# A change to a kernel

A Trainium2 kernel in raw Bass. Each change is traced through the code before it is run; then its result is given, and at the end why.

## The inputs

From the reference program:

~~~python
D_MODEL = 1024
BATCH = 1
SEQ = 1024
DEPTH = 2
GRID_W = 64
CTX_LEN = 256
N_MIXERS = 3
N_MOD = 6
EPS = 1e-6
F32 = jnp.float32
GLA_HEADS = 4
GLA_DK = D_MODEL // 2
GLA_DV = D_MODEL
GLA_HK = GLA_DK // GLA_HEADS
GLA_HV = GLA_DV // GLA_HEADS
GLA_GATE_RANK = 16
GLA_TAU = 16.0
GLA_CHUNK = 64
GLA_IN = 2 * GLA_DK + 2 * GLA_DV
MLA_HEADS = 8
MLA_NOPE = 128
MLA_ROPE = 64
MLA_QK = MLA_NOPE + MLA_ROPE
MLA_V = 128
MLA_Q_RANK = 256
MLA_KV_RANK = 128
MLA_IN = MLA_Q_RANK + MLA_KV_RANK + MLA_ROPE
MLA_QBLOCK = 128
ROPE_THETA = 10000.0
SSM_INNER = 2 * D_MODEL
SSM_HEADDIM = 64
SSM_HEADS = SSM_INNER // SSM_HEADDIM
SSM_STATE = 128
SSM_GROUPS = 4
SSM_CONV = 3
SSM_CHUNK = 64
SSM_BC = SSM_GROUPS * SSM_STATE
SSM_XBC = SSM_INNER + 2 * SSM_BC
SSM_IN = SSM_INNER + SSM_XBC + 2 * SSM_HEADS
FFN_HIDDEN = 2816
FFN_CONV = 3
N_GLA = len(range(0, DEPTH, N_MIXERS))
N_MLA = len(range(1, DEPTH, N_MIXERS))
N_SSM = len(range(2, DEPTH, N_MIXERS))
~~~

The reference program's inputs, by name, type and shape:

~~~text
x: float32 [1, 1024, 1024]
c: float32 [1, 1024]
ctx: float32 [1, 256, 1024]
c_ctx: float32 [1024]
ada_w: float32 [2, 1024, 6144]
ada_b: float32 [2, 6144]
norm_mix_w: float32 [2, 1024]
norm_ffn_w: float32 [2, 1024]
ffn_w_up: float32 [2, 1024, 5632]
ffn_conv_w: float32 [2, 3, 5632]
ffn_conv_b: float32 [2, 5632]
ffn_w_down: float32 [2, 2816, 1024]
gla_w_in: float32 [1, 1024, 3072]
gla_w_g1: float32 [1, 2, 1024, 16]
gla_w_g2: float32 [1, 2, 16, 512]
gla_b_g: float32 [1, 2, 512]
gla_norm_w: float32 [1, 256]
gla_w_out: float32 [1, 1024, 1024]
mla_w_in: float32 [1, 1024, 448]
mla_q_a_norm: float32 [1, 256]
mla_w_uq: float32 [1, 256, 1536]
mla_kv_a_norm: float32 [1, 128]
mla_w_ukv: float32 [1, 128, 2048]
mla_q_norm: float32 [1, 192]
mla_k_norm: float32 [1, 192]
mla_w_out: float32 [1, 1024, 1024]
ssm_w_in: float32 [0, 1024, 5184]
ssm_conv_w: float32 [0, 3, 3072]
ssm_conv_b: float32 [0, 3072]
ssm_dt_bias: float32 [0, 2, 32]
ssm_a_log: float32 [0, 2, 32]
ssm_d: float32 [0, 32]
ssm_norm_w: float32 [0, 2048]
ssm_w_out: float32 [0, 2048, 1024]
~~~

## The kernel

This version passes the check below. Parts that the changes do not touch are left out, as marked.

~~~python
import itertools
from contextlib import ExitStack, contextmanager
import numpy as np
import concourse.bass as bass
from concourse import mybir
F32 = mybir.dt.float32
F32R = mybir.dt.float32r
ACT = mybir.ActivationFunctionType
ALU = mybir.AluOpType
AX = mybir.AxisListType
P = 128
D = 1024
KD = D // P
CTX, SEQ = 256, 1024
T = CTX + SEQ
NT = T // P
EPS = 1e-6
BANK = 512
KB = 1024
GH, GDK, GDV = 4, 128, 256
# ... lines 21 to 27 left out
PICKS = 1 + LEVELS - COARSE + 1
# ... lines 29 to 37 left out
BOTH_SEQ = ((0, CTX, 1), (CTX, T, 0))
# ... lines 39 to 44 left out
    def __init__(self, nc, ctx):
        self.nc, self.ctx, self.n = nc, ctx, 0
        self.stage_sems = []
        self.ps = ctx.enter_context(nc.psum_tensor("ps", [P, 8, BANK], F32))
        self.psf = self.ps[:, :, :].rearrange("p b n -> p (b n)")
        self.total = self.at("squares_total", 218, [P, T])
    def at(self, name, kb, shape, dt=F32):
        self.n += 1
        return self.nc.alloc_sbuf_tensor_at(f"{name}_{self.n}", shape, dt, offset=int(kb * KB))
    def sem(self, name):
        self.n += 1
        self.stage_sems.append(self.nc.alloc_semaphore(name=f"{name}_{self.n}"))
        return self.stage_sems[-1]
# ... lines 58 to 64 left out
    def sems(self, *names):
        return [self.sem(n) for n in names]
# ... lines 67 to 69 left out
    def __init__(self, c, adaw_d):
        self.c, self.adaw_d = c, adaw_d
        c.mod = c.at("mod", 17, [P, 96, 2])
        c.normw = c.at("normw", 17.75, [P, 4, KD])
        c.ones = c.at("ones", 18, [P, P])
        c.ident = c.at("ident", 18.5, [P, P])
        c.eps = c.at("eps", 19, [P, 1])
        c.q_scale = c.at("q_scale", 20.5, [P, 2 * GH])
        self.cond = c.at("cond", 91, [P, 2, D])
        self.bias = c.at("adab", 99, [P, 96])
# ... lines 80 to 84 left out
        raw = c.at("adaw_first", 101, [P, self.FIRST, D])
        junk = c.at("adaw_product", 211, [P, 2, D])
        column = c.at("cond_column", 219, [P, KD, 2])
        bias_in, cond_in, column_in, consts_in, cond_set, column_set, multiplied, mod_set, eps_set = c.sems(
            "adab_in", "cond_in", "column_in", "consts_in", "cond_set", "column_set", "mod_multiplied", "mod_set",
            "eps_set")
        x_in = [c.sem(f"x_in{k}") for k in range(KD)]
        w_in = [c.sem(f"adaw_in{n}") for n in range(self.FIRST)]
        on_pe = len(self.ON_PE)
        sums = c.psf[:, 4 * BANK:4 * BANK + 2 * on_pe].rearrange("p (n j) -> p n j", j=2)
        @block.sync
        def _(sp):
            sp.dma_start(self.cond[:, :, :], cond_d.broadcast_to([P, 2, D])).then_inc(cond_in, 16)
            sp.dma_start(column[:, :, :], column_d).then_inc(column_in, 16)
            sp.dma_start(self.bias[:, :], adab_d).then_inc(bias_in, 16)
            for n in range(self.FIRST):
                source = turned_d[self.ON_PE.index(n)] if n in self.ON_PE else self.adaw_d[n]
                sp.dma_start(raw[:, n, :], source).then_inc(w_in[n], 16)
        @block.scalar
        def _(act):
            for k in range(KD):
                act.dma_start(x[:, k, :], x_d[:, k, :]).then_inc(x_in[k], 16)
                if k == 0:
                    for dst, src in ((c.ones[:, :], ones_d[0]), (c.normw[:, :, :], normw_d),
                                     (c.ident[:, :], ones_d[1])):
                        act.dma_start(dst, src).then_inc(consts_in, 16)
            act.wait_ge(cond_in, 16)
            act.activation(self.cond[:, :, :], self.cond[:, :, :], ACT.Silu).then_inc(cond_set, 1)
            act.wait_ge(column_in, 16)
            act.activation(column[:, :, :], column[:, :, :], ACT.Silu).then_inc(column_set, 1)
# ... lines 115 to 149 left out
    def later(self, block, blocks, conds, slots, kb, junk, tiles, opened=None):
        c = self.c
        raw = c.at("adaw_ring", kb, [P, slots, D])
        w_in = [c.sem(f"adaw_ring{s}") for s in range(slots)]
        mod_set = c.sem("mod_set")
        ends = list(itertools.accumulate(len(conds(n)) for n in blocks))
        def load(sp, tile):
            if tile == 0 and opened is not None:
                sp.wait_ge(*opened)
            for i in range(tile * len(blocks) // tiles, (tile + 1) * len(blocks) // tiles):
                if i >= slots:
                    sp.wait_ge(mod_set, ends[i - slots])
                sp.dma_start(raw[:, i % slots, :], self.adaw_d[blocks[i]]).then_inc(w_in[i % slots], 16)
        @block.vector
        def _(dve):
            done = 0
            for i, n in enumerate(blocks):
                dve.wait_ge(w_in[i % slots], 16 * (i // slots + 1))
                for j in conds(n):
                    if done:
                        dve.wait_ge(mod_set, done)
                    self.dot(dve, raw[:, i % slots, :], n, j, junk).then_inc(mod_set, 1)
                    done += 1
        return load, (mod_set, ends[-1])
def normalise(c, block, layer, which, x, h_hi, h_lo, kb, first, seqs, total=None, x_in=None, consts_in=None,
# ... lines 175 to 181 left out
        total = c.at("total", kb + 20, [P, T])
    rstd = c.at("rstd", kb + 25, [P, T])
    gain = c.at("gain", 20.75, [P, KD, 2])
    gain_set, squared, added, summed, logged, rstd_set, scaled, hi_set, low_first, lo_set = c.sems(
        "gain_set", "squared", "added", "summed", "logged", "rstd_set", "scaled", "hi_set", "low_first",
        "lo_set")
# ... lines 188 to 192 left out
    def root(a, b):
        return rstd[:, a:b] if b <= CTX else latent_rstd[:, a - CTX:b - CTX]
# ... lines 195 to 221 left out
    def _(dve):
# ... lines 223 to 234 left out
        def scale(k):
            if k >= 3:
                dve.wait_ge(lo_set, k - 2)
                if ns > 1:
                    dve.wait_ge(low_first, k - 2)
            for a, b, j in seqs:
                dve.scalar_tensor_tensor(wide[:, k % 3, a:b], x[:, k, a:b], gain[:, k, j:j + 1], root(a, b),
                                         ALU.mult, ALU.mult).then_inc(scaled, 1)
# ... lines 243 to 245 left out
        for k in range(KD):
            if k + 1 < KD:
                scale(k + 1)
            for q, (a, b, j) in enumerate(seqs):
                dve.wait_ge(hi_set, ns * k + q + 1)
                low = dve.scalar_tensor_tensor(h_lo[:, k, a:b], wide[:, k % 3, a:b], c.mod[:, base + k, j:j + 1],
# ... lines 252 to 254 left out
    def _(pe):
        if x_in is not None:
            pe.wait_ge(consts_in, 48)
            for k in range(KD):
                pe.wait_ge(squared, k + 1)
# ... lines 260 to 265 left out
        if summing:
            pe.wait_ge(added, KD)
        for t, m in groups:
            mm = pe.matmul(c.psf[:, pad + t - first:pad + t - first + m], c.ones[:, :], total[:, t:t + m],
# ... lines 270 to 277 stand in the diff
    w_in, hi_set, split = c.sems("placed_in", "placed_hi_set", "placed_split")
    @block.sync
    def _(sp):
        sp.wait_ge(*freed)
        sp.dma_start(raw[:, :, :, :], w_d[0:2].rearrange("s p k n -> p s k n")).then_inc(w_in, 16)
    @block.gpsimd
    def _(pool):
        pool.wait_ge(w_in, 16)
        for s in range(2):
            pool.tensor_scalar(w_hi[:, s, :, :], raw[:, s, :, :], 1.0, 1.0, ALU.mult, ALU.mult
                               ).then_inc(hi_set, 1)
            pool.wait_ge(hi_set, s + 1)
            pool.tensor_tensor(w_lo[:, s, :, :], raw[:, s, :, :], w_hi[:, s, :, :].bitcast(F32),
# ... lines 291 to 298 stand in the diff
    copied = [c.sem(f"copied{s}") for s in range(2)]
    spilled = c.sem("spilled")
    span = slice(groups[0][0], T)
    w_in = [c.sem(f"w_in{s}") for s in range(2)]
    n, pad = sum(m for _, m in groups), lead(groups)
    @block.sync
    def _(sp):
        if load_more is not None:
            for m in range(tiles):
                sp.wait_ge(split, m + 1)
                sp.dma_start(raw[:, m % 2, :, :], w_d[m]).then_inc(w_in[m % 2], 16)
                if m:
# ... lines 311 to 317 stand in the diff
        if beside is not None and on == "scalar":
            sp.dma_start(*beside).then_inc(copied[0], 16)
            sp.wait_ge(copied[0], 16)
# ... lines 321 to 326 stand in the diff
                pool.wait_ge(done, i * 2 + s + 1)
                pool.nop(nofuse=True)
                pool.tensor_scalar(w_hi[:, s, :, :], raw[:, s, :, :], 1.0, 1.0, ALU.mult,
                                   ALU.mult).then_inc(hi_set, 1)
                pool.wait_ge(hi_set, i * 2 + (s + 1 - 2 * have))
                pool.tensor_tensor(w_lo[:, s, :, :], raw[:, s, :, :],
                                   w_hi[:, s, :, :].bitcast(F32), ALU.subtract).then_inc(split, 1)
    @block.tensor
    def _(pe):
        pe.sem_inc(done, 2)
# ... lines 337 to 350 left out
        if tokens is not None:
            turn, finished, value = tokens
# ... lines 353 to 436 left out
    raw = c.at("wg1", kb, [P, KD, 64])
    w_hi = c.at("wg1_hi", kb + 2, [P, KD, 64], F32R)
    w_lo = c.at("wg1_lo", kb + 4, [P, KD, 64], F32R)
    w_in, hi_set, split = c.sems("wg1_in", "wg1_hi_set", "wg1_split")
    @block.scalar
    def _(act):
        act.dma_start(raw[:, :, :], wg1_d).then_inc(w_in, 16)
    @block.gpsimd
    def _(pool):
        pool.wait_ge(w_in, 16)
        pool.tensor_scalar(w_hi[:, :, :], raw[:, :, :], 1.0, 1.0, ALU.mult, ALU.mult).then_inc(hi_set, 1)
        pool.wait_ge(hi_set, 1)
        pool.tensor_tensor(w_lo[:, :, :], raw[:, :, :], w_hi[:, :, :].bitcast(F32),
                           ALU.subtract).then_inc(split, 1)
    return w_hi, w_lo, split
def gla_low_rank(c, block, weights, h_hi, h_lo, g1, psum_read):
    w_hi, w_lo, split = weights
    pad = lead(ALL)
    done, ones_set, read = c.sems("g1_done", "g1_ones", "g1_read")
    @block.gpsimd
    def _(pool):
        pool.memset(g1[:, :], 1.0).then_inc(ones_set, 1)
    @block.tensor
    def _(pe):
        pe.wait_ge(split, 1)
        pe.wait_ge(*psum_read)
        for t, m in ALL:
            for k in range(KD):
                for a, b in split_passes(w_hi, w_lo, h_hi, h_lo):
                    mm = pe.matmul(c.psf[0:64, pad + t:pad + t + m], a[:, k, :], b[:, k, t:t + m],
                                   start=(k == 0 and a is w_hi and b is h_hi),
                                   stop=(k == KD - 1 and a is w_lo))
        mm.then_inc(done, 1)
    @block.scalar
    def _(act):
        act.wait_ge(done, 1)
        act.wait_ge(ones_set, 1)
        for q in (0, 32):
            act.activation(g1[q:q + RANK, :], c.psf[q:q + RANK, pad:pad + T], ACT.Copy).then_inc(read, 1)
def first_value_weights(c, block, wvr_d, w_read, ring_read):
    W = 256
    raw = c.at("wvr_raw", 61, [P, 2, KD, W])
    w_hi = c.at("wvr_hi", 181, [P, 2, KD, W], F32R)
    w_lo = c.at("wvr_lo", 197, [P, 2, KD, W], F32R)
    w_in, hi_set, split = c.sems("wvr0_in", "wvr0_hi_set", "wvr0_split")
    @block.sync
    def _(sp):
        sp.wait_ge(*w_read)
        sp.dma_start(raw[:, 0, :, :], wvr_d[0]).then_inc(w_in, 16)
    @block.gpsimd
    def _(pool):
        pool.wait_ge(w_in, 16)
        pool.wait_ge(*ring_read)
        pool.tensor_scalar(w_hi[:, 0, :, :], raw[:, 0, :, :], 1.0, 1.0, ALU.mult, ALU.mult).then_inc(hi_set, 1)
        pool.wait_ge(hi_set, 1)
        pool.tensor_tensor(w_lo[:, 0, :, :], raw[:, 0, :, :], w_hi[:, 0, :, :].bitcast(F32),
                           ALU.subtract).then_inc(split, 1)
    return raw, w_hi, w_lo
class ScanGates:
    def __init__(self, c):
        W = GH * GDK
        self.tree_raw = c.at("tree_raw", 71, [P, 2 * NBLK * P])
        self.tree = c.at("tree", 61, [P, 2, NBLK * P], F32R)
        self.lg_hi = c.at("lg_hi", 181, [P, 2, W], F32R)
        self.lg_lo = c.at("lg_lo", 185, [P, 2, W], F32R)
        self.x = c.at("gate", 197, [P, W])
        self.lg = c.at("lg", 199, [P, W])
        self.w2 = c.at("w2", 201, [64, W])
        self.g1s = c.at("g1_chunk", 19.25, [64, P])
def gla_values(c, wvr_d, vr_d, h_hi, h_lo, modulate, weights, gates, g1, w2_d, tree_d):
    nc, W, RING = c.nc, 256, 5
    tiles = 2 * D // W
    raw, w_hi, w_lo = weights
    out = c.at("vr_out", 218, [P, RING, W])
    hi_set, split, done, read, small, tree_set = c.sems("wvr_hi_set", "wvr_split", "vr_done", "vr_read", "w2_in",
                                                        "tree_set")
    w_in = [c.sem(f"wvr_in{s}") for s in range(2)]
    stored = [c.sem(f"vr_stored{q}") for q in range(RING)]
    g1_copied, gate_done, gate_read, neg_set, exp_set, log_set, lg_set, lgh_set, lg_split = c.sems(
        "g1_copied", "gate_done", "gate_read", "neg_set", "exp_set", "log_set", "lg_set", "lgh_set", "lg_split")
# ... lines 517 to 521 left out
    with c.stage() as block:
        load_more, modulated = modulate.later(block, range(48, 96), lambda n: (0, 1) if n < 64 else (0,), 3, 77,
                                              c.psf[:, 6 * BANK:8 * BANK], tiles)
# ... lines 525 to 585 left out
        def _(act):
# ... lines 587 to 628 left out
            for q in range(RING):
                act.wait_ge(stored[q], (2 * NT // RING * (tiles // 2) + 1) * 16)
        @block.vector
        def _(dve):
            for d in range(2):
# ... lines 634 to 638 left out
                dve.wait_ge(log_set, d + 1)
                dve.scalar_tensor_tensor(gates.lg[:, :], gates.x[:, :], 0.0, gates.lg[:, :], ALU.min,
                                         ALU.subtract).then_inc(lg_set, 1)
# ... lines 642 to 648 stand in the diff
    state = c.at("state", 157, [P, U, GDV])
    e = c.at("decay", 165, [P, 2, NBLK * P])
    w2 = c.at("w2", 175, [64, GH * GDK])
    decayed_log = c.at("gate_log", 177, [P, GH * GDK])
    att = c.at("att", 205, [P, 2, 2, P])
    kt = c.at("k_turned", 179, [P, 2, P])
# ... lines 655 to 660 stand in the diff
        "w2_in", "mask_in", "v_first", "v_rest", "g1_copied", "gate_done", "abs_set", "exp_set", "log_set", "lg_set",
        "lgh_set", "lg_split", "e_done", "e_set", "q_set", "fade_set", "k_set", "tree_done", "turned", "kt_set",
        "cleared", "picked", "o_done", "o_added", "ks_done", "s_set")
    E_PS, TREE_PS, DIAG_PS, O_PS, KS_PS, GATE_PS = 0, 2 * BANK, 4 * BANK, 5 * BANK, 6 * BANK, 7 * BANK
    TURN_PS = DIAG_PS + P
# ... lines 666 to 668 left out
    def ends(s):
        return isinstance(s, int) and s == NT - 1
    def steps(eng, body, unrolled=False):
# ... lines 672 to 686 left out
    with c.stage() as block:
        @block.sync
        def _(sp):
            sp.dma_start(mask[:, :, :], mask_d).then_inc(mask_in, 16)
# ... lines 691 to 696 stand in the diff
                for u in range(U):
                    d, h = divmod(u, GH)
                    pool.wait_ge(e_set, s * U + (u + 1))
                    pool.wait_ge(turned, s * U + (u + 1))
                    for lo, hi in zip(PARTS, PARTS[1:]):
                        pool.tensor_tensor(
# ... lines 703 to 705 left out
                            ALU.mult).then_inc(k_set, 1)
            steps(pool, body)
        @block.tensor
        def _(pe):
# ... lines 710 to 728 left out
            def products(s, u, chunk):
                d, h = divmod(u, GH)
                raw = slice(h, h + 1), slice(GH + h, GH + h + 1)
                query, key = (qk[:, at, bass.ds(chunk[d] * P, P)][:, 0, :] for at in raw)
# ... lines 733 to 804 left out
        def _(act):
# ... lines 806 to 827 left out
            def gate_log(s, d):
                act.wait_ge(abs_set, s * 2 + (d + 1))
                act.activation(decayed_log[:, :], decayed_log[:, :], ACT.Exp, scale=-1.0).then_inc(exp_set, 1)
                act.wait_ge(exp_set, s * 2 + (d + 1))
                act.activation(decayed_log[:, :], decayed_log[:, :], ACT.Ln, bias=1.0).then_inc(log_set, 1)
            def gate_high(s, d):
                act.wait_ge(lg_set, s * 2 + (d + 1))
                if not begins(s):
                    act.wait_ge(e_done, s * U + (d * GH - GH))
                act.activation(lg_hi[:, d, :], gate_ps, ACT.Copy).then_inc(lgh_set, 1)
            def decay(s, u):
                act.wait_ge(e_done, s * U + (u + 1))
                if not begins(s) or u >= 2:
                    act.wait_ge(q_set, s * U + (u - 1))
                    act.wait_ge(fade_set, s * U + (u - 1))
# ... lines 843 to 848 stand in the diff
            act.sem_inc(log_set, 2)
            act.sem_inc(lgh_set, 2)
            decay(0, 0)
# ... lines 852 to 866 stand in the diff
                        keep_output(s + (-1), U - 1, prev)
                    if nxt and u in (1, 5):
                        gate_input(s + 1, u // 4, nxt)
                    if nxt and u in (2, 6):
                        gate_size(s + 1, u // 4)
                    if nxt and u in (3, 7):
                        gate_log(s + 1, u // 4)
                    if nxt and u == 4:
# ... lines 875 to 880 stand in the diff
            dve.sem_inc(o_added, 1)
            dve.sem_inc(lg_set, 2)
            dve.sem_inc(lg_split, 2)
# ... lines 884 to 894 left out
            def query(s, u, chunk):
                d, h = divmod(u, GH)
                dve.wait_ge(e_set, s * U + (u + 1))
                if u >= 4 or not begins(s):
                    dve.wait_ge(o_done, s * U + (u - 1))
                dve.tensor_tensor(
                    qd[:, u % 4, :].rearrange("p (b t) -> p b t", t=P),
                    e[:, u % 2, CUM * P:NQUERY * P].rearrange("p (b t) -> p b t", t=P),
                    qk[:, h, bass.ds(chunk[d] * P, P)].unsqueeze(1).broadcast_to([P, NQUERY, P]), ALU.mult
                ).then_inc(q_set, 1)
# ... lines 905 to 918 left out
            def update(s, u, chunk, fresh):
                d, h = divmod(u, GH)
                if not fresh:
                    oc = o[:, bass.ds(chunk[d], 1), h * GDV:(h + 1) * GDV]
                    dve.wait_ge(o_done, s * U + (u + 3))
                    dve.wait_ge(o_added, s * U + 1)
                    dve.tensor_tensor(oc, c.psf[:, O_PS:O_PS + GDV].unsqueeze(1), oc, ALU.add
                                      ).then_inc(o_added, 1)
                dve.wait_ge(ks_done, s * U + (u + 3))
                dve.wait_ge(s_set, s * U + U)
                dve.wait_ge(fade_set, s * U + (u + 1))
                dve.scalar_tensor_tensor(state[:, u, :], state[:, u, :], fade[:, u % 4:u % 4 + 1],
                                         c.psf[:, KS_PS:KS_PS + GDV], ALU.mult, ALU.add
                                         ).then_inc(s_set, 1)
# ... lines 933 to 945 stand in the diff
                        update(s + (-1), U - 1, prev, prev_fresh)
                    if nxt and u in (3, 7):
                        gate_sum(s + 1, u // 4)
                    if nxt and u == 4:
                        gate_low(s + 1, 0)
                    if prev and u == 0:
# ... lines 952 to 1046 stand in the diff
PRODUCTS = (0, 1, 2, 4, 3, 5, 6)
DOWN = (1, 6, 5, 0, 2, 3, 4)
TO = (("11",), ("21",), ("21", "22"), ("11",), ("21",), ("22",), ("12",))
ONTO = (4, 5, 6)
# ... lines 1051 to 1058 left out
def block_ffn(c, block, layer, resid, first, seqs, wup_d, conv_d, wdn_d, blocks_d, spill_d, out_d, squares):
# ... lines 1060 to 1068 left out
    low = c.at("x_low", 141, [P, KD, T], F32R)
# ... lines 1070 to 1078 left out
    raw = c.at("up_raw", 181, [P, 2, KD, P])
    s1, s2, s4 = (c.at(f"w_sum{q}", kb, [P, HK, P]) for q, kb in ((1, 189), (2, 191), (4, 215)))
    w_hi = [c.at(f"w_hi{q}", 193 + 4 * q, [P, HK, P], F32R) for q in range(RING)]
    w_lo = [c.at(f"w_lo{q}", 195 + 4 * q, [P, HK, P], F32R) for q in range(RING)]
    y = c.at("conv", 205, [P, 2, n])
    sq = c.at("resid_sq", 205, [P, HK, W])
# ... lines 1085 to 1095 left out
    (small, gain_set, summed, logged, rstd_set, scaled, scaled1, shifted, differed, x_hi_set, x_split) = c.sems(
        "small", "gain_set", "summed", "logged", "rstd_set", "scaled", "scaled1", "shifted", "differed",
        "x_hi_set", "x_split")
# ... lines 1099 to 1117 left out
        at = V0 if half else G0
        return c.psf[:, at:at + n]
    late = u(1)
# ... lines 1121 to 1128 left out
    def units(eng, body, end=FT):
# ... lines 1130 to 1135 left out
    def down_steps(eng, q, body, head, after=None):
# ... lines 1137 to 1195 left out
        def load(q, k, ring):
            sp.dma_start(d_raw[ring][:, :], blocks_d[DOWN[q], k]).then_inc(d_in[ring], 16)
# ... lines 1198 to 1336 left out
        for at, m in pieces(V0, n):
# ... lines 1338 to 1435 left out
        def high(pos, k, source, bias):
            name = PRODUCTS[pos]
            if bias is None:
                act.activation(x_hi[name][:, k, :], source[:, k, :], ACT.Copy).then_inc(x_hi_set, 1)
            else:
                act.activation(x_hi[name][:, k, :], source[:, k, :], ACT.Identity, bias=bias
                               ).then_inc(x_hi_set, 1)
# ... lines 1443 to 1518 left out
        ready = (None, None, s3_set, None, s2_set, s1_set, s4_set)
# ... lines 1520 to 1597 left out
        def scale(k, half):
            at, end = first + half * W, first + half * W + W
            for a, b, j in seqs:
                a, b = max(a, at), min(b, end)
                if a < b:
                    dve.scalar_tensor_tensor(resid[:, k, a:b], resid[:, k, a:b], gain[:, k, j:j + 1],
                                             late[:, a - first:b - first], ALU.mult, ALU.mult
                                             ).then_inc(scaled1 if half else scaled, 1)
# ... lines 1606 to 1784 left out
        def _(sp):
            for dst, src in pairs:
                sp.dma_start(dst, src).then_inc(done, 16)
            sp.wait_ge(done, 16 * len(pairs))
def gla_layer(c, a, x0):
    h_hi = c.at("h0_hi", 101, [P, KD, T], F32R)
    h_lo = c.at("h0_lo", 141, [P, KD, T], F32R)
    qk = c.at("qk", 21, [P, 2 * GH, T])
    g1 = c.at("g1", 213, [64, T])
    def keep(act, m, ps):
        return act.activation(qk[:, bass.ds(m, 1), :], ps.unsqueeze(1), ACT.Copy,
                              scale=c.q_scale[:, bass.ds(m, 1)])
    modulate = Modulation(c, a["adaw"])
    with c.stage() as block:
# ... lines 1799 to 1801 left out
        ready = normalise(c, block, 0, 0, x0, h_hi, h_lo, 181, 0, BOTH_SEQ, None, x_in, consts_in, eps_set, multiply)
        load_more, modulated = modulate.later(block, range(16, 48), lambda n: (0, 1), 4, 181,
                                              c.psf[:, 6 * BANK:8 * BANK], 2 * GH, (ready, KD))
        psum_read, split = project(c, block, a["wqk"], 2 * GH, KD, h_hi, h_lo, ALL, 61, keep, ready=ready,
                                   load_more=load_more)
        gla_low_rank(c, block, low_rank, h_hi, h_lo, g1, psum_read)
        weights = first_value_weights(c, block, a["wvr"], split, modulated)
    gates = ScanGates(c)
# ... lines 1810 to 1826 stand in the diff
    def evacuate(dve, m, ps):
        for a, b, j in seqs:
            r = resid[:, bass.ds(m, 1), a:b]
            last = dve.scalar_tensor_tensor(
                r, ps[:, a - first:b - first].unsqueeze(1),
                c.mod[:, bass.ds(m + (layer * 48 + 2 * KD), 1), j:j + 1], r, ALU.mult, ALU.add)
            if b < T:
# ... lines 1834 to 1840 stand in the diff
                  a[f"blocks{layer}"], a[f"spill{layer}"], out_d, squares=out_d is None)
KEYS = ((0, 512), (512, 512), (1024, 256))
def mla_constants(c, block, a):
    qa, kva = c.at("qa", 213, [P, 2]), c.at("kva", 213.25, [P, 1])
    fold, half = c.at("fold", 212, [P, P]), c.at("half", 212.5, [P, P])
    norms, rope = c.at("qk_norms", 20, [P, 4]), c.at("rope", 206, [P, T])
    consts_in = c.sem("consts_in")
    @block.sync
    def _(sp):
        pairs = ((qa[:, :], a["qa"]), (kva[:, :], a["kva"]), (norms[:, 0:2], a["qn"]), (norms[:, 2:4], a["kn"]),
                 (half[:, :], a["eye"][2]), (fold[:, :], a["eye"][3]), (rope[:, :], a["rope"]))
        for dst, src in pairs:
            sp.dma_start(dst, src).then_inc(consts_in, 16)
        sp.wait_ge(consts_in, 16 * len(pairs))
    return qa, kva, norms, half, fold, rope
def mla_latents(c, block, raw, cq_hi, cq_lo, ckv, ckv_hi, ckv_lo, k_pe, pe_sq, consts):
    nc = c.nc
    sq = c.at("sq", 21, [P, 4, T])
    total = c.at("total", 41, [P, 2, T])
    rstd = c.at("rstd", 51, [P, 2, T])
    full = c.at("full", 61, [P, 2, T])
    turn = c.at("turn", 71, [P, T])
    qa, kva, norms, half, fold, rope = consts
    squared, summed, logged, rstd_set, full_set, hi_set, lo_set, rotated, folded, copied = c.sems(
# ... lines 1865 to 1869 left out
    def _(act):
        for j in range(4):
            act.activation(sq[:, j, :], raw[:, j, :], ACT.Square).then_inc(squared, 1)
        for n, (at, width) in enumerate(((A, Q_RANK), (B, P))):
            act.wait_ge(summed, n + 1)
            act.activation(total[:, n, :], c.psf[:, at:at + T], ACT.Ln, scale=1.0 / width,
                           bias=c.eps[:, :]).then_inc(logged, 1)
# ... lines 1877 to 1925 left out
PREPARE = {0: (("w", 0),), 5: (("k", 0),), 6: (("k", 1),), 7: (("k", 2),), 8: (("k_sum", 0),),
# ... lines 1927 to 1934 left out
def attention(c, block, a, cq_hi, cq_lo, ckv, ckv_hi, ckv_lo, k_pe, pe_sq, rope, norms, o2, latents):
# ... lines 1936 to 1952 left out
    sq = c.at("k_sq", 176, [P, T])
# ... lines 1954 to 1962 left out
    MAX, NEG, SUM, INV, LOG, QR = range(6)
# ... lines 1964 to 1971 left out
    (s_done, max_set, neg_set, p_set, inv_set, normed, turned, pth_set, ptl_set, pv_done, o_set) = c.sems(
        "s_done", "max_set", "neg_set", "p_set", "inv_set", "normed", "turned", "pth_set", "ptl_set",
        "pv_done", "o_set")
# ... lines 1975 to 1986 left out
    squared = [piece for steps in PREPARE.values() for piece in steps if piece[0] in ("q", "q_pe")]
# ... lines 1988 to 2000 left out
        def load(h, slot):
            sp.dma_start(wk[:, :], a["wukv"][h, :, 0:P]).then_inc(wk_in, 16)
            sp.dma_start(wq[:, :, :], a["wuq"][h]).then_inc(wq_in, 16)
            if begins(h):
                sp.wait_ge(*rope_read)
            else:
                sp.wait_ge(piece_done, (h - 1) * NP + number("v", 0) + 1)
            sp.dma_start(wv[:, slot, :], a["wukv"][h, :, P:2 * P]).then_inc(wv_in, 16)
# ... lines 2009 to 2388 left out
    raw = c.at("latents", 101, [P, 4, T])
# ... lines 2390 to 2392 left out
        ready = normalise(c, block, 1, 0, resid, h_hi, h_lo, 101, 0, BOTH_SEQ, c.total)
# ... lines 2394 to 2408 left out
        placed = place_weights(c, block, a["wmo"], 181, KD, pieces)
    y_hi = c.at("y1_hi", 53, [P, KD, T], F32R)
    y_lo = c.at("y1_lo", 93, [P, KD, T], F32R)
    with c.stage() as block:
        ready = split_outputs(c, block, o2, y_hi, y_lo)
# ... lines 2414 to 2416 left out
    hi_set, lo_set = c.sems("y_hi_set", "y_lo_set")
    @block.scalar
    def _(act):
        for k in range(MH):
            act.activation(y_hi[:, k, CTX:T], o2[:, k, :], ACT.Copy).then_inc(hi_set, 1)
    @block.vector
    def _(dve):
        for k in range(MH):
            dve.wait_ge(hi_set, k + 1)
            dve.tensor_tensor(y_lo[:, k, CTX:T], o2[:, k, :], y_hi[:, k, CTX:T].bitcast(F32), ALU.subtract
                              ).then_inc(lo_set, 1)
# ... lines 2428 to 2432 left out
        resid = gla_layer(c, a, x0)
# ... lines 2434 to 2439 left out
    mask = np.zeros((2, P, PICKS, P), np.float32)
# ... lines 2441 to 2443 left out
        low, high = np.minimum(t, edge), np.maximum(t, edge)
# ... lines 2445 to 2453 left out
    mask[1] = mask[0][::-1, :, ::-1]
# ... lines 2455 to 2459 left out
    at = np.arange(SEQ)
# ... lines 2461 to 2476 left out
def lay_out(i):
    i = {k: np.asarray(v) for k, v in i.items()}
    tokens = np.concatenate([i["ctx"][0], i["x"][0]])
# ... lines 2480 to 2490 left out
    half = np.zeros((P, P), np.float32)
# ... lines 2492 to 2498 left out
    g1 = np.zeros((D, 64), np.float32)
    w2 = np.zeros((64, dk), np.float32)
    for d in range(2):
        g1[:, 32 * d:32 * d + RANK] = i["gla_w_g1"][0, d]
        w2[32 * d:32 * d + RANK] = i["gla_w_g2"][0, d]
        w2[32 * d + RANK] = i["gla_b_g"][0, d]
# ... lines 2505 to 2511 stand in the diff
        a[f"up{n}"] = tiles_of(up, P)
        taps = np.concatenate([i["ffn_conv_w"][n], i["ffn_conv_b"][n][None]])
        a[f"conv{n}"] = np.ascontiguousarray(
# ... lines 2515 to 2531 left out
def kernel(**inputs):
# ... lines 2533 to 2536 left out
    drams = {k: nc.dram_tensor(f"in_{k}", v.shape, F32, kind="ExternalInput").ap()
             for k, v in arrays.items()}
    drams["vr"] = nc.dram_tensor("vr", (NT, P, 2 * D), F32).ap()
    drams["spill"] = nc.dram_tensor("spill", (P, KD, SEQ), F32).ap()
    drams["spill0"] = nc.dram_tensor("spill0", (P, KD, T), F32).ap()
    drams["blocks0"] = nc.dram_tensor("blocks0", (7, PAIRS, P, T // 2), F32).ap()
    drams["spill1"] = nc.dram_tensor("spill1", (P, KD, SEQ), F32).ap()
    drams["blocks1"] = nc.dram_tensor("blocks1", (7, PAIRS, P, SEQ // 2), F32).ap()
# ... lines 2545 to 2549 left out
~~~

## The check

Each version is built for the chip and then run in the instruction-level simulator with its race detector on. The run must end, and the outputs must be finite and agree with the reference within bounds. A version can fail by a data race, a semaphore race, a deadlock, NaN or inf, wrong values, a read of memory that it has not written, or a refusal by the build. The simulator fills memory that was never written with NaN and refuses most reads of bytes that still belong to an earlier tile.

## Change 1, to the kernel above

~~~diff
--- before.py
+++ after.py
@@ -270,8 +270,8 @@
                            start=True, stop=True)
         mm.then_inc(summed, 1)
     return lo_set
-def weight_tiles(c, kb, kt):
-    return (c.at("w_raw", kb, [P, 2, kt, P]), c.at("w_hi", kb + kt, [P, 2, kt, P], F32R),
+def weight_tiles(c, kb, kt, raw=None):
+    return (c.at("w_raw", kb, [P, 2, kt, P]) if raw is None else raw, c.at("w_hi", kb + kt, [P, 2, kt, P], F32R),
             c.at("w_lo", kb + 2 * kt, [P, 2, kt, P], F32R))
 def place_weights(c, block, w_d, kb, kt, freed):
     raw, w_hi, w_lo = weight_tiles(c, kb, kt)
@@ -291,8 +291,8 @@
                                ALU.subtract).then_inc(split, 1)
     return raw, w_hi, w_lo
 def project(c, block, w_d, tiles, kt, x_hi, x_lo, groups, kb, evacuate, on="scalar", beside=None,
-            squares=None, ready=None, tokens=None, load_more=None, placed=None, spill=None):
-    raw, w_hi, w_lo = placed or weight_tiles(c, kb, kt)
+            squares=None, ready=None, tokens=None, load_more=None, placed=None, spill=None, loaded=None):
+    raw, w_hi, w_lo = placed or weight_tiles(c, kb, kt, loaded)
     have = 0 if placed is None else 1
     hi_set, split, done, read, squared, summed = c.sems(
         "w_hi_set", "w_split", "tile_done", "tile_read", "squared", "squares_added")
@@ -311,7 +311,7 @@
                     load_more(sp, m - 1)
             load_more(sp, tiles - 1)
             return
-        with sp.Fori(have, tiles // 2, 1) as i:
+        with sp.Fori(have if loaded is None else 1, tiles // 2, 1) as i:
             for s in range(2):
                 sp.wait_ge(split, i * 2 + s + 1)
                 sp.dma_start(raw[:, s, :, :], w_d[i * 2 + s]).then_inc(w_in[s], 16)
@@ -321,6 +321,9 @@
     @block.gpsimd
     def _(pool):
         pool.sem_inc(split, 2 + 2 * have)
+        if loaded is not None:
+            for s in range(2):
+                pool.sem_inc(w_in[s], 16)
         with pool.Fori(have, tiles // 2, 1) as i:
             for s in range(2):
                 pool.wait_ge(w_in[s], (i + (1 - have)) * 16)
@@ -642,7 +645,7 @@
                 dve.wait_ge(lgh_set, d + 1)
                 dve.tensor_tensor(gates.lg_lo[:, d, :], gates.lg[:, :], gates.lg_hi[:, d, :].bitcast(F32),
                                   ALU.subtract).then_inc(lg_split, 1)
-def gla_scan(c, qk, v, o, g1, gates, mask_d, w2_d, vr_d):
+def gla_scan(c, qk, v, o, g1, gates, mask_d, w2_d, vr_d, norm, wgo_d):
     nc, U = c.nc, 2 * GH
     tree, g1s, lg_hi, lg_lo = gates.tree, gates.g1s, gates.lg_hi, gates.lg_lo
     mask = c.at("mask", 151, [P, 2, PICKS * P])
@@ -655,6 +658,10 @@
     qd = c.at("q_decayed", 189, [P, 4, NQUERY * P])
     kd = [c.at("k_decayed0", 208, [P, NKEY * P]), c.at("k_decayed1", 218, [P, NKEY * P])]
     fade = c.at("fade", 19.75, [P, 4])
+    junk = c.at("o_squares", 203, [P, 2, GDV])
+    wgo = norm.wgo
+    squared, logged, rs_set, wgo_in, r_in, column_in = c.sems(
+        "o_squared", "o_logged", "o_rs_set", "wgo_in", "r_in", "gnorm_in")
     (w2_in, mask_in, v_first, v_rest, g1_copied, gate_done, abs_set, exp_set, log_set, lg_set, lgh_set, lg_split,
      e_done, e_set, q_set, fade_set, k_set, tree_done, turned, kt_set, cleared, picked, o_done, o_added,
      ks_done, s_set) = c.sems(
@@ -691,6 +698,14 @@
             for at, sem in ((slice(0, 2), v_first), (slice(2, NT), v_rest)):
                 sp.dma_start(v[:, at, :], vr_d[at, :, 0:D].rearrange("t p n -> p t n")).then_inc(sem, 16)
             sp.dma_start(w2[:, :], w2_d).then_inc(w2_in, 16)
+            sp.dma_start(norm.column[:, :], norm.column_d).then_inc(column_in, 16)
+            sp.wait_ge(g1_copied, 2 * NT)
+            sp.dma_start(norm.r[0][:, :], vr_d[0, :, D:2 * D]).then_inc(r_in, 16)
+            sp.wait_ge(e_done, NT * U)
+            sp.dma_start(wgo[:, :, :, :], wgo_d[0:2].rearrange("s p k n -> p s k n")).then_inc(wgo_in, 16)
+            sp.wait_ge(column_in, 16)
+            sp.wait_ge(r_in, 16)
+            sp.wait_ge(wgo_in, 16)
         @block.gpsimd
         def _(pool):
             def body(pool, s, chunk, nxt, prev, fresh, prev_fresh):
@@ -843,6 +858,19 @@
                     act.wait_ge(k_set, s * (U * KPARTS) + (u - 1) * KPARTS)
                 act.activation(e[:, u % 2, :], c.psf[:, E_PS:E_PS + NBLK * P], ACT.Exp,
                                scale=1.0 / TAU).then_inc(e_set, 1)
+            def square(s, n, tile):
+                before = 0 if isinstance(s, int) and s == 2 else (s - 6) * (2 * GH)
+                if n >= 2 or not isinstance(before, int) or before:
+                    act.wait_ge(squared, before + (n - 1))
+                h = n % GH
+                act.activation(junk[:, n % 2, :].unsqueeze(1), o[:, bass.ds(tile, 1), h * GDV:(h + 1) * GDV],
+                               ACT.Square, accum_out=norm.ms[:, bass.ds(tile, 1), h]).then_inc(squared, 1)
+            def root(tiles, squares, n):
+                act.wait_ge(squared, squares)
+                act.activation(norm.rs[:, tiles, :], norm.ms[:, tiles, :], ACT.Ln, scale=1.0 / GDV,
+                               bias=c.eps[:, :]).then_inc(logged, 1)
+                act.wait_ge(logged, n)
+                act.activation(norm.rs[:, tiles, :], norm.rs[:, tiles, :], ACT.Exp, scale=-0.5).then_inc(rs_set, 1)
             act.sem_inc(g1_copied, 2)
             act.sem_inc(abs_set, 2)
             act.sem_inc(exp_set, 2)
@@ -852,15 +880,15 @@
             decay(0, 1)
             def body(act, s, chunk, nxt, prev, fresh, prev_fresh):
                 for u in range(U):
-                    act.wait_ge(turned, s * U + (u + 3))
-                    act.wait_ge(ks_done, s * U + (u + 1))
-                    act.activation(kt[:, u % 2, :], c.psf[:, TURN_PS:TURN_PS + P], ACT.Copy
-                                   ).then_inc(kt_set, 1)
                     fading(s, u)
                     if u + 2 < U:
                         decay(s, u + 2)
                     elif nxt:
                         decay(s + 1, u + 2 - U)
+                    act.wait_ge(turned, s * U + (u + 3))
+                    act.wait_ge(ks_done, s * U + (u + 1))
+                    act.activation(kt[:, u % 2, :], c.psf[:, TURN_PS:TURN_PS + P], ACT.Copy
+                                   ).then_inc(kt_set, 1)
                     if u and fresh:
                         keep_output(s, u - 1, chunk)
                     elif not u and prev_fresh:
@@ -875,6 +903,15 @@
                         gate_high(s + 1, 0)
                     if prev and u == 0:
                         gate_high(s, 1)
+                    if prev and not prev_fresh and 1 <= u <= GH:
+                        if u == 1:
+                            act.wait_ge(o_added, s * U + 1)
+                        for n in (2 * u - 2, 2 * u - 1):
+                            square(s, n, prev[n // GH])
+                    if isinstance(s, int) and s == 2 and u == GH + 1:
+                        root(slice(0, 2), 2 * GH, 1)
+                    if ends(s) and u == GH + 1:
+                        root(slice(3, NT - 1), 8 * GH, 2)
             steps(act, body)
         @block.vector
         def _(dve):
@@ -933,13 +970,14 @@
             dve.wait_ge(mask_in, 16)
             dve.wait_ge(cleared, 1)
             query(0, 0, (0, 1))
+            query(0, 1, (0, 1))
             def body(dve, s, chunk, nxt, prev, fresh, prev_fresh):
                 for u in range(U):
                     attention(s, u)
-                    if u + 1 < U:
-                        query(s, u + 1, chunk)
+                    if u + 2 < U:
+                        query(s, u + 2, chunk)
                     elif nxt:
-                        query(s + 1, 0, nxt)
+                        query(s + 1, u + 2 - U, nxt)
                     if u:
                         update(s, u - 1, chunk, fresh)
                     elif prev:
@@ -952,95 +990,80 @@
                         gate_low(s, 1)
             steps(dve, body, unrolled=True)
             update(NT - 1, U - 1, (NT - 1, 2), False)
-def gla_finish(c, block, o, y_hi, y_lo, gnorm_d, vr_d):
-    nc = c.nc
-    gnorm = c.at("gnorm", 101, [P, GDV])
-    ms = c.at("mean_square", 102, [P, 2, GH])
-    rs = c.at("o_rstd", 102.25, [P, 2, GH])
-    junk = c.at("squares", 103, [P, GH, GDV])
-    r = c.at("r", 151, [P, 2, D])
+class OutputNorm:
+    def __init__(self, c, column_d):
+        self.ms = c.at("mean_square", 20, [P, NT, GH])
+        self.rs = c.at("o_rstd", 20.25, [P, NT, GH])
+        self.column, self.column_d = c.at("gnorm_column", 19.875, [P, 2]), column_d
+        self.wgo = c.at("wgo_first", 181, [P, 2, KD, P])
+        self.r = [c.at("r0", 213, [P, D]), c.at("r1", 151, [P, D]), c.at("r2", 155, [P, D])]
+def gla_finish(c, block, o, y_hi, y_lo, norm, vr_d):
+    junk = c.at("squares", 101, [P, 2 * GH, GDV])
     y = c.at("y", 159, [P, 2, D])
-    small, squared, logged, rs_set, normed, gated, turned, hi_set, lo_set = c.sems(
-        "small", "squared", "logged", "rs_set", "normed", "gated", "y_turned", "y_hi_set", "y_lo_set")
-    r_in = [c.sem(f"r_in{s}") for s in range(2)]
-    def tiles(eng, ahead, behind):
-        ahead(0, 0)
-        with eng.Fori(0, NT // 2 - 1, 1) as i:
-            ahead(i, 1)
-            behind(i, 0)
-            ahead(i + 1, 0)
-            behind(i, 1)
-        ahead(NT // 2 - 1, 1)
-        behind(NT // 2 - 1, 0)
-        behind(NT // 2 - 1, 1)
-    @block.sync
-    def _(sp):
-        sp.dma_start(gnorm[:, :], gnorm_d.broadcast_to([P, GDV])).then_inc(small, 16)
+    late = slice(2, NT, NT - 3)
+    squared, logged, rs_set, normed, turned, hi_set, lo_set = c.sems(
+        "squared", "logged", "rs_set", "normed", "y_turned", "y_hi_set", "y_lo_set")
+    r_in = [c.sem(f"r_in{s}") for s in range(3)]
+    def turned_half(half):
+        return c.ps[:, 6 + half, :].rearrange("p (k t) -> p k t", t=P)
     @block.scalar
     def _(act):
-        act.preload_act_table_set("natural_log_exp_and_others")
-        act.sem_inc(squared, GH)
-        def sums(i, s):
-            t = i * 2 + s
-            act.wait_ge(gated, t + 1)
-            act.dma_start(r[:, s, :], vr_d[t, :, D:2 * D]).then_inc(r_in[s], 16)
+        def load(t):
+            act.dma_start(norm.r[t % 3][:, :], vr_d[t, :, D:2 * D]).then_inc(r_in[t % 3], 16)
+        load(1)
+        load(2)
+        for n, t in enumerate((2, NT - 1)):
             for h in range(GH):
-                act.wait_ge(squared, t * GH + (h + 1))
-                act.activation(junk[:, h, :].unsqueeze(1), o[:, bass.ds(t, 1), h * GDV:(h + 1) * GDV],
-                               ACT.Square, accum_out=ms[:, s, h:h + 1]).then_inc(squared, 1)
-            act.wait_ge(squared, t * GH + 2 * GH)
-            act.wait_ge(normed, t * GH + GH)
-            act.activation(rs[:, s, :], ms[:, s, :], ACT.Ln, scale=1.0 / GDV, bias=c.eps[:, :]
-                           ).then_inc(logged, 1)
-            act.wait_ge(logged, t + 1)
-            act.activation(rs[:, s, :], rs[:, s, :], ACT.Exp, scale=-0.5).then_inc(rs_set, 1)
-        def high(i, s):
-            t = i * 2 + s
+                act.activation(junk[:, n * GH + h, :], o[:, t, h * GDV:(h + 1) * GDV], ACT.Square,
+                               accum_out=norm.ms[:, t, h:h + 1]).then_inc(squared, 1)
+        act.wait_ge(squared, 2 * GH)
+        act.activation(norm.rs[:, late, :], norm.ms[:, late, :], ACT.Ln, scale=1.0 / GDV, bias=c.eps[:, :]
+                       ).then_inc(logged, 1)
+        act.wait_ge(logged, 1)
+        act.activation(norm.rs[:, late, :], norm.rs[:, late, :], ACT.Exp, scale=-0.5).then_inc(rs_set, 1)
+        for t in range(NT):
+            if t + 3 < NT:
+                act.wait_ge(normed, (t + 1) * GH)
+                load(t + 3)
             for half in range(2):
-                act.wait_ge(turned, t * 2 + (half + 5))
-                act.activation(y_hi[:, 4 * half:4 * half + 4, bass.ds(t * P, P)],
-                               c.ps[:, 6 + half, :].rearrange("p (k t) -> p k t", t=P),
-                               ACT.Copy).then_inc(hi_set, 1)
-        tiles(act, sums, high)
+                act.wait_ge(turned, t * 2 + half + 1)
+                act.activation(y_hi[:, half::2, t * P:(t + 1) * P], turned_half(half), ACT.Copy,
+                               scale=norm.column[:, half:half + 1]).then_inc(hi_set, 1)
     @block.vector
     def _(dve):
-        dve.sem_inc(gated, 2)
-        dve.sem_inc(lo_set, 2)
-        dve.sem_inc(normed, 2 * GH)
-        dve.wait_ge(small, 16)
-        def norm(i, s):
-            t = i * 2 + s
-            dve.wait_ge(turned, t * 2 + 2)
-            dve.wait_ge(rs_set, t + 1)
+        dve.sem_inc(r_in[0], 16)
+        def scale(t):
+            if t >= 2:
+                dve.wait_ge(turned, t * 2 - 2)
+            dve.wait_ge(r_in[t % 3], (t // 3 + 1) * 16)
+            if t in (2, NT - 1):
+                dve.wait_ge(rs_set, 1)
             for h in range(GH):
                 w = slice(h * GDV, (h + 1) * GDV)
-                dve.scalar_tensor_tensor(y[:, s, w].unsqueeze(1), o[:, bass.ds(t, 1), w],
-                                         rs[:, s, h:h + 1], gnorm[:, :].unsqueeze(1), ALU.mult, ALU.mult
-                                         ).then_inc(normed, 1)
-            dve.wait_ge(r_in[s], (i + 1) * 16)
-            dve.wait_ge(normed, t * GH + 3 * GH)
-            dve.tensor_tensor(y[:, s, :], y[:, s, :], r[:, s, :], ALU.mult).then_inc(gated, 1)
-        def low(i, s):
-            t = i * 2 + s
+                dve.scalar_tensor_tensor(y[:, t % 2, w], o[:, t, w], norm.rs[:, t, h:h + 1], norm.r[t % 3][:, w],
+                                         ALU.mult, ALU.mult).then_inc(normed, 1)
+        def low(t):
             for half in range(2):
-                at = slice(4 * half, 4 * half + 4)
-                dve.wait_ge(hi_set, t * 2 + (half + 1))
-                dve.tensor_tensor(y_lo[:, at, bass.ds(t * P, P)],
-                                  c.ps[:, 6 + half, :].rearrange("p (k t) -> p k t", t=P),
-                                  y_hi[:, at, bass.ds(t * P, P)].bitcast(F32), ALU.subtract
-                                  ).then_inc(lo_set, 1)
-        tiles(dve, norm, low)
+                dve.wait_ge(hi_set, t * 2 + half + 1)
+                dve.scalar_tensor_tensor(y_lo[:, half::2, t * P:(t + 1) * P], turned_half(half),
+                                         norm.column[:, half:half + 1],
+                                         y_hi[:, half::2, t * P:(t + 1) * P].bitcast(F32), ALU.mult, ALU.subtract
+                                         ).then_inc(lo_set, 1)
+        scale(0)
+        for t in range(NT):
+            if t + 1 < NT:
+                scale(t + 1)
+            low(t)
     def turn(pe, t):
-        if t == 0:
-            pe.sem_inc(turned, 4)
-        pe.wait_ge(gated, t + 3)
+        pe.wait_ge(normed, (t + 1) * GH)
         for half in range(2):
-            pe.wait_ge(lo_set, t * 2 + (half + 1))
-            for k in range(4):
-                at = (4 * half + k) * P
-                mm = pe.transpose(c.ps[:, 6 + half, k * P:(k + 1) * P], y[:, t % 2, at:at + P], c.ident[:, :])
+            if t:
+                pe.wait_ge(lo_set, t * 2 + half - 1)
+            for n in range(4):
+                at = (2 * n + half) * P
+                mm = pe.transpose(c.ps[:, 6 + half, n * P:(n + 1) * P], y[:, t % 2, at:at + P], c.ident[:, :])
             mm.then_inc(turned, 1)
-    return turn, lo_set, 2
+    return turn, lo_set, 0
 HK = KD // 2
 PAIRS = FT // 2
 RING = 3
@@ -1810,17 +1833,18 @@
     gla_values(c, a["wvr"], a["vr"], h_hi, h_lo, modulate, weights, gates, g1, a["w2"], a["tree"])
     v = c.at("v", 71, [P, NT, D])
     o = c.at("o", 111, [P, NT, D])
-    gla_scan(c, qk, v, o, g1, gates, a["mask"], a["w2"], a["vr"])
+    norm = OutputNorm(c, a["gnorm_column"])
+    gla_scan(c, qk, v, o, g1, gates, a["mask"], a["w2"], a["vr"], norm, a["wgo"])
     y_hi = c.at("y_hi", 21, [P, KD, T], F32R)
     y_lo = c.at("y_lo", 61, [P, KD, T], F32R)
     resid = c.at("resid", 141, [P, KD, T])
     with c.stage() as block:
-        tokens = gla_finish(c, block, o, y_hi, y_lo, a["gnorm"], a["vr"])
+        tokens = gla_finish(c, block, o, y_hi, y_lo, norm, a["vr"])
         add_projection(c, block, a["wgo"], y_hi, y_lo, resid, ALL, BOTH_SEQ, 0, 181, (resid[:, :, :], a["xT"]),
-                       c.total, tokens=tokens, spill=a["spill0"])
+                       c.total, tokens=tokens, spill=a["spill0"], loaded=norm.wgo)
     return resid
 def add_projection(c, block, w_d, y_hi, y_lo, resid, groups, seqs, layer, kb, load, total, ready=None,
-                   tokens=None, placed=None, spill=None):
+                   tokens=None, placed=None, spill=None, loaded=None):
     first = groups[0][0]
     added = c.sem("resid_added")
     sq = c.at("resid_sq", kb + 3 * KD, [P, 2, T])
@@ -1834,7 +1858,7 @@
                 last.then_inc(added, 1)
         return last
     project(c, block, w_d, KD, KD, y_hi, y_lo, groups, kb, evacuate, on="vector", beside=load,
-            squares=(resid, sq, total), ready=ready, tokens=tokens, placed=placed, spill=spill)
+            squares=(resid, sq, total), ready=ready, tokens=tokens, placed=placed, spill=spill, loaded=loaded)
 def block_layer(c, a, layer, resid, first, seqs, out_d=None):
     with c.stage() as block:
         block_ffn(c, block, layer, resid, first, seqs, a[f"up{layer}"], a[f"conv{layer}"], a[f"dn{layer}"],
@@ -2505,7 +2529,7 @@
     a["wg1"] = tiles_of(g1, 64)[0]
     a["w2"] = w2
     a["tree"], a["mask"] = tree_constants()
-    a["gnorm"] = i["gla_norm_w"].reshape(1, GDV)
+    a["gnorm_column"] = np.ascontiguousarray(i["gla_norm_w"].reshape(2, P).T)
     a["wgo"] = tiles_of(i["gla_w_out"][0], P)
     for n in range(2):
         up = i["ffn_w_up"][n].reshape(D, 2, FT, P).transpose(0, 2, 1, 3).reshape(D, -1)
~~~

### Trace

1. The diff, hunk by hunk.
- `weight_tiles`, `project`, `add_projection`: a `loaded` buffer replaces `w_raw`; the sync loop starts at 1; GpSimd adds 16 to each `w_in[s]`.
- `gla_scan` head: `junk` at 203 KiB, `[P, 2, GDV]`; semaphores `squared`, `logged`, `rs_set`, `wgo_in`, `r_in`, `column_in`.
- Scan sync block: DMAs into `norm.column`, `norm.r[0]` (213) and `wgo` (181).
- Scan ScalarE: new `square` and `root`; the `kt` copy moves behind `fading` and `decay`; squares of `prev` tiles; two `root` calls.
- Scan VectorE: `query` runs two ahead into `qd[:, u % 4]`.
- `OutputNorm`, new `gla_finish`: `ms` (20), `rs` (20.25), `column` (19.875), three `r` slots, banks 6 and 7, `turned`, `normed`, `lo_set`; returns offset 0.
- `gla_layer`, `lay_out`: wiring, `gnorm_column`.

2. `loaded` in `project`, with `have` = 0 and 8 tiles. GpSimd sets `split` = 2 and `w_in[s]` = 16. Trip 0 waits `w_in[s] >= 16`, met by its own increment, and splits `wgo`, so `split` reaches 3 and 4. Sync trip 1 waits `split >= 3` for s = 0 and 4 for s = 1, so it overwrites a slot only after it was split. Its DMA brings `w_in` to 32, the value GpSimd trip 1 wants. The preload is complete at `sp.wait_ge(wgo_in, 16)` in the previous stage. The DMA page of the Trainium skill warns that a DMA semaphore should be 0 at its first DMA use; here `w_in` and `r_in[0]` hold an engine-written 16. On `w_in` the increment precedes the DMA through `split`; on `r_in[0]` through `normed >= 4`. Each threshold then has one possible set of increments.

3. Aliases of the new buffers in the scan.
- `wgo` covers 181 to 189 KiB, over `lg_hi` (181–185) and `lg_lo` (185–189), ending where `qd` begins. The DMA waits `e_done >= NT * U` = 80, the count `decay(9, 7)` waits for: 72 + 8. The matmuls that read `lg_hi` are left out; `gate_high` uses `e_done` as its own guard for overwriting `lg_hi`.
- `r0` covers 213 to 217 KiB, inside `g1` (213–218). `g1_copied` is 2 preset plus 2 for each of 9 later steps, 20 = `2 * NT`, the wait of the DMA. `kd[0]` at 208 and `kd[1]` at 218 depend on `NKEY`, which is left out.
- `junk` covers 203 to 205 KiB, ending at `att`; the sizes behind `qd` are left out.
- `ms` and `rs` are 160 bytes each, below `q_scale` at 20.5; `column` lies 128 bytes above `fade`, which needs 16.

4. The squares. `steps` is left out; the printed `query(0, 0, (0, 1))` and `update(NT - 1, U - 1, (NT - 1, 2), False)` give chunks (0,1), (1,0), then (s, 11 − s). Step 0 and steps 2 to 5 meet tiles first, steps 1 and 6 to 9 second. So `prev and not prev_fresh` holds at s = 2, 7, 8, 9. At s = 2 `before` = 0 and `squared` runs to 8, the wait of `root(slice(0, 2), 8, 1)`. At s = 7 `before` = 8, n = 0 waits 7, which is the last write of `junk[:, 0]` (n = 6 of step 2). At s = 9 `before` = 24 and the count ends at 32 = `8 * GH`. Tiles squared: (6,5), (7,4), (8,3), exactly `slice(3, 9)`. Tiles 2 and 9 are `late = slice(2, 10, 7)`, done in `gla_finish`. Every row of `ms` is written before its `Ln`.

5. Is `o` final when squared? `act.wait_ge(o_added, s * U + 1)` at s = 2 is 17. One increment is preset; `update` itself waits `s * U + 1` at the start of step s, so the count grows by 8 per step, fresh steps included through `keep_output` (left out). The preset plus 16 includes `update(1, 7)`, issued at step 2, u = 0. A fresh step-2 `keep_output(2, 0)` at u = 1 on ScalarE could add one: 1 + 8 + 7 + 1 = 17 without `update(1, 7)`? That copy needs `o_done` for (2, 0), whose matmul writes the single `O_PS` bank and so must follow the read of that bank by `update(1, 7)`; the TensorE wait is left out. At s = 7 to 9 only VectorE increments.

6. `query` two ahead. `query(s, u)` waits `o_done >= s*U + u − 1`; `update(s, u)` shows a preset of 2, so that is the output of item u − 4, the previous reader of slot `u % 4`. In iteration u, `query(u + 2)` needs item u − 2 done, which does not depend on `update(u − 1)` behind it. It also needs `e_set` for `decay(u + 2)`, issued in ScalarE iteration u.

7. Cycle on ScalarE? With the old order the `kt` copy of u came first; now `decay(u + 2)` does. It waits `q_set` and `fade_set` for item u (count u + 1; `fading(s, u)` is just ahead, `query(u)` ran two iterations back), `k_set` for item u, and `e_done` for item u + 2. GpSimd item u waits `turned >= s*U + u + 1`, the transpose of item u − 2 given the preset of 2, which needs no `kt` copy later than u − 3. The open point is whether TensorE issues the `e` matmuls of item u + 2 before anything that waits for `kt_set` of item u. Those lines are left out. On VectorE, `query(u + 2)` precedes `update(u − 1)`, so `decay(u + 2)` must not need that update: ScalarE iteration u − 1 ends with `keep_output(u − 2)`, the gate calls, the `square` calls or `root`, and its `kt` copy waits `ks_done` for item u − 3. The `o_added` wait at u = 1 needs `update(s − 1, 7)`, behind `query(s, 2)`, which needs `decay(s, 2)` from iteration 0, already issued. The printed lines form no cycle.

8. `gla_finish`, the `r` ring. t = 0: preset 16. t = 3 waits `r_in[0] >= 32`, loaded after `normed >= 4`. t = 4, slot 1: 32, loaded after `normed >= 8`. t = 9, slot 0: 64 = preset + loads 3, 6, 9. One DMA per slot is in flight. `r1` and `r2` cover 151–159, `y` 159–167; `resid` at 141–181 overlaps them, as the old `r` and `y` did, and its load is `beside` with `on="vector"`, whose lines are left out.

9. Banks 6 and 7. `turn(t)` half h waits `lo_set >= 2t + h − 1`, which is `low(t − 1)` half h; that waited `hi_set`, so both readers are done. `scale(t)` waits `turned >= 2t − 2`, both halves of tile t − 2, the previous user of `y[:, t % 2]`. `low(t)` brings `lo_set` to 2t + 2 with no preset, matching the offset change from 2 to 0. Order check: `scale(t + 1)` needs load t + 1, issued in ScalarE iteration t − 2 after `normed` of tile t − 2, so it is reachable.

10. Values. Half h holds blocks k = 2n + h, written to `y_hi[:, half::2]`. A head has 256 features, so block k uses gnorm part k % 2 = half, and `reshape(2, P).T` puts that part in column `half`. The product o·rs·r·gnorm is unchanged. `low` has one PSUM tensor input and an SBUF pointer scalar; the PSUM page allows one. `Square`, `Ln` and `Exp` use operand forms already printed in the removed block, apart from a strided `late` view.

11. Weighing. No fault follows from the printed lines. The riskiest new access is the `wgo` DMA over `lg_hi` and `lg_lo`, closed by `sp.wait_ge(e_done, NT * U)`; next is the square of tile `prev[1]` at s = 2, closed by `o_added >= 17`. The remaining exposure is a deadlock through the unseen TensorE order, or an overlap by sizes left out. The forecast is a pass.

Verdict before the run: it passes the check (chance of passing: 66 in 100).

### Result

The version passed the check. It also gave the right result on a Trainium2 chip.

## Why change 1 passed

A near version read memory that it had not written, or went out of bounds:

~~~text
RuntimeError: Attempt to read data for sbuf tensor w_raw_207_10281 (id: 74) accessed memory that's potentially conflicting with
  - wgo_first_157_3141 (line 53, 
~~~

From that version to this one (the hunks that bear on the fault; one other is left out):

~~~diff
--- before.py
+++ after.py
@@ -271,6 +271,6 @@
         mm.then_inc(summed, 1)
     return lo_set
-def weight_tiles(c, kb, kt):
-    return (c.at("w_raw", kb, [P, 2, kt, P]), c.at("w_hi", kb + kt, [P, 2, kt, P], F32R),
+def weight_tiles(c, kb, kt, raw=None):
+    return (c.at("w_raw", kb, [P, 2, kt, P]) if raw is None else raw, c.at("w_hi", kb + kt, [P, 2, kt, P], F32R),
             c.at("w_lo", kb + 2 * kt, [P, 2, kt, P], F32R))
 def place_weights(c, block, w_d, kb, kt, freed):
@@ -292,6 +292,6 @@
     return raw, w_hi, w_lo
 def project(c, block, w_d, tiles, kt, x_hi, x_lo, groups, kb, evacuate, on="scalar", beside=None,
-            squares=None, ready=None, tokens=None, load_more=None, placed=None, spill=None, loaded=False):
-    raw, w_hi, w_lo = placed or weight_tiles(c, kb, kt)
+            squares=None, ready=None, tokens=None, load_more=None, placed=None, spill=None, loaded=None):
+    raw, w_hi, w_lo = placed or weight_tiles(c, kb, kt, loaded)
     have = 0 if placed is None else 1
     hi_set, split, done, read, squared, summed = c.sems(
@@ -312,5 +312,5 @@
             load_more(sp, tiles - 1)
             return
-        with sp.Fori(1 if loaded else have, tiles // 2, 1) as i:
+        with sp.Fori(have if loaded is None else 1, tiles // 2, 1) as i:
             for s in range(2):
                 sp.wait_ge(split, i * 2 + s + 1)
@@ -660,5 +660,5 @@
     fade = c.at("fade", 19.75, [P, 4])
     junk = c.at("o_squares", 203, [P, 2, GDV])
-    wgo = c.at("wgo_first", 181, [P, 2, KD, P])
+    wgo = norm.wgo
     squared, logged, rs_set, wgo_in, r_in, column_in = c.sems(
         "o_squared", "o_logged", "o_rs_set", "wgo_in", "r_in", "gnorm_in")
@@ -996,4 +996,5 @@
         self.rs = c.at("o_rstd", 20.25, [P, NT, GH])
         self.column, self.column_d = c.at("gnorm_column", 19.875, [P, 2]), column_d
+        self.wgo = c.at("wgo_first", 181, [P, 2, KD, P])
         self.r = [c.at("r0", 213, [P, D]), c.at("r1", 151, [P, D]), c.at("r2", 155, [P, D])]
 def gla_finish(c, block, o, y_hi, y_lo, norm, vr_d):
@@ -1841,8 +1842,8 @@
         tokens = gla_finish(c, block, o, y_hi, y_lo, norm, a["vr"])
         add_projection(c, block, a["wgo"], y_hi, y_lo, resid, ALL, BOTH_SEQ, 0, 181, (resid[:, :, :], a["xT"]),
-                       c.total, tokens=tokens, spill=a["spill0"], loaded=True)
+                       c.total, tokens=tokens, spill=a["spill0"], loaded=norm.wgo)
     return resid
 def add_projection(c, block, w_d, y_hi, y_lo, resid, groups, seqs, layer, kb, load, total, ready=None,
-                   tokens=None, placed=None, spill=None, loaded=False):
+                   tokens=None, placed=None, spill=None, loaded=None):
     first = groups[0][0]
     added = c.sem("resid_added")
~~~

The easiest place to break was the hand-over of the preloaded weights between two stages. With `loaded` set, the sync loop in `project` starts at 1, so trip 0 of the GpSimd loop splits `raw[:, s, :, :]` with no DMA in that stage. The only writer is the scan's DMA into `wgo`, finished at `sp.wait_ge(wgo_in, 16)`.

In the near version that writer used the tensor `wgo_first`, allocated inside `gla_scan`. `weight_tiles` then allocated a second tensor, `w_raw`, at the same 181 KiB with the same shape `[P, 2, 8, P]`. The first read of `w_raw` met bytes last written as `wgo_first`, the two names in the message. The reader is likely the first `pool.tensor_scalar` of trip 0; the message does not name it.

The rule comes from the message and the check: most reads must go through the same tensor that last wrote the bytes. This version keeps one tensor: `self.wgo` in `OutputNorm`, `wgo = norm.wgo`, `loaded=norm.wgo`, and `... if raw is None else raw`. Other callers still allocate `w_raw`, and their own DMA fills it before any read.

Both names cover 181 to 189 KiB, so the near version would likely have read the right weights on a chip (not run).

The trace in hindsight. Step 2 decided it: it named `wgo` as the tensor split on trip 0 and tied it to `sp.wait_ge(wgo_in, 16)`, without stating that a second name would be refused. Step 7 says GpSimd item u "needs no `kt` copy later than u − 3"; the TensorE waits that fix this are not printed, so the number is a guess. Step 10 names the strided `late` view as the only new operand form; the scan's `square` also has one, `accum_out=norm.ms[:, bass.ds(tile, 1), h]`, where the removed block wrote to the fixed slice `ms[:, s, h:h + 1]`. Steps 3, 4, 5, 7 and 8 rested on left-out lines: `NKEY`, the size of `qd`, `steps`, `keep_output`, the TensorE order, the `beside` load. The run ended without a fault, which settles the deadlock doubt of step 7 and the overlap doubts of steps 3 and 8 for the check; the chip run gave the right result.

To carry over. When a load moves into an earlier stage and the later stage skips its first DMA, check that the reader receives the same tensor object that the DMA wrote, not a new allocation at the same offset.
